# A change to a kernel

A Trainium2 kernel in Tile for eight cores. Each change is traced through the code before it is run; then its result is given, and at the end why.

## The inputs

From the reference program:

~~~python
D_MODEL = 1024
BATCH = 1
SEQ = 512
DEPTH = 1
DEC_BATCH = 1
DEC_SEQ = 1024
PAST_LEN = 128
GRID_W = 64
HEAD_DIM = 64
RMS_EPS = 1e-6
NEG_INF = -1e30
NA_HEADS = 8
NA_WIN_ROWS = 8
NA_WIN_COLS = 16
NA_COL_BLOCK = 16
NA_KEY_COLS = NA_COL_BLOCK + NA_WIN_COLS
DIFF_HEADS = 4
DIFF_Q_BLOCK = 128
DIL_PAIRS = ((128, 1), (512, 4), (2048, 16))
DIL_GROUPS = 3
DIL_HEADS = 4
DIL_Q_BLOCK = 64
A_W = NA_HEADS * HEAD_DIM
B_QK = DIFF_HEADS * 2 * HEAD_DIM
B_W = DIFF_HEADS * 2 * HEAD_DIM
C_QKV = DIL_GROUPS * DIL_HEADS * HEAD_DIM
C_W = DIL_HEADS * HEAD_DIM
N_BRANCH = 3
IN_SPLITS = (A_W, A_W, A_W, A_W, B_QK, B_QK, B_W, B_W, C_QKV, C_QKV, C_QKV, C_W, N_BRANCH * D_MODEL)
IN_WIDTH = 4 * A_W + 2 * B_QK + 2 * B_W + 3 * C_QKV + C_W + N_BRANCH * D_MODEL
kernel_name = 'hybrid_natten_diff_dilated_encoder'
_drawn_inputs = setup_float32
def setup_float32(seed: int = 0) -> dict:
    key = jax.random.key(0)
    ks = jax.random.split(key, 13)
    f32 = jnp.float32
    nrm = lambda k_, shape: jax.random.normal(k_, shape, dtype=f32)
    return {
        'x_prompt': nrm(ks[0], (BATCH, SEQ, D_MODEL)),
        'x_sample': nrm(ks[1], (DEC_BATCH, DEC_SEQ, D_MODEL)),
        'g_norm': 1.0 + 0.05 * nrm(ks[2], (DEPTH, D_MODEL)),
        'w_in': nrm(ks[3], (DEPTH, D_MODEL, IN_WIDTH)) * D_MODEL ** -0.5,
        'b_gate': 0.1 * nrm(ks[4], (DEPTH, N_BRANCH, D_MODEL)),
        'rpb': 0.1 * nrm(ks[5], (DEPTH, NA_HEADS, 2 * NA_WIN_ROWS - 1, 2 * NA_WIN_COLS - 1)),
        'lam_qk': 0.1 * nrm(ks[6], (DEPTH, 4, HEAD_DIM)),
        'g_diff': 1.0 + 0.05 * nrm(ks[7], (DEPTH, 2 * HEAD_DIM)),
        'w_br_a': nrm(ks[8], (DEPTH, A_W, D_MODEL)) * A_W ** -0.5,
        'w_br_b': nrm(ks[9], (DEPTH, B_W, D_MODEL)) * B_W ** -0.5,
        'w_br_c': nrm(ks[10], (DEPTH, C_W, D_MODEL)) * C_W ** -0.5,
        'w_out': nrm(ks[11], (DEPTH, D_MODEL, D_MODEL)) * D_MODEL ** -0.5,
        'g_final': 1.0 + 0.05 * nrm(ks[12], (D_MODEL,)),
    }
def setup_float32(seed=0):
    import zlib
    import numpy as np
    out = dict(_drawn_inputs(seed))
    spreads = {}
    factors = {'b_gate': 5.637, 'rpb': 8.0, 'g_diff': 4.317}
    for name, (base, spread) in spreads.items():
        noise = np.random.default_rng([zlib.crc32(name.encode()), seed]).standard_normal(out[name].shape)
        drawn = base * np.exp(spread * noise) if base else spread * noise
        out[name] = __import__('jax').numpy.asarray(drawn.astype(out[name].dtype))
    for name, factor in factors.items():
        out[name] = (out[name] * factor).astype(out[name].dtype)
    return out
def setup_inputs():
    return {k: jnp.asarray(v).astype(jnp.bfloat16) for k, v in setup_float32(0).items()}
~~~

## The kernel

This version passes the check below. Parts that the changes do not touch are left out, as marked.

~~~python
import numpy as np
import ml_dtypes
import concourse.bass as bass
from concourse import mybir
from concourse.libnrt import PhysicalAddress
from concourse.replica_groups import get_dma_mask_from_physical, logical_to_physical_core_id
BF = mybir.dt.bfloat16
F32 = mybir.dt.float32
F16 = mybir.dt.float16
AF = mybir.ActivationFunctionType
ALU = mybir.AluOpType
AX = mybir.AxisListType
GROUP = [list(range(8))]
NEG = -1e30
LAM_INIT = 0.2
EPS = 1e-6
def input_shard_spec():
    ax = ("core_a", "core_b", "hbm")
    return {"x_prompt": (None, ax, None), "x_sample": (None, ax, None)}
def _slopes(n):
    return 2.0 ** (-8.0 * np.arange(1, n + 1) / n)
def _table_b():
    out = np.zeros((8, 128, 1792), np.float16)
    a = np.arange(128)[:, None]
    f = np.arange(1792)[None, :]
    for c in range(8):
        out[c] = -_slopes(4)[c // 2] * np.abs(2 * a + (c % 2) - (f - 768))
    return out
# ... lines 29 to 43 left out
A_KINDS = ((0, 0, 8, 16), (0, 12, 0, 16), (8, 12, 4, 16))
A_NK = (256, 384, 384)
A_OFF = (0, 256, 640)
# ... lines 47 to 51 left out
        k0 = 4 if kind == 2 else 0
        nr = A_NK[kind] // 32
        for ci, (cb, ks) in enumerate(((0, 0), (1, 8), (3, 32))):
# ... lines 55 to 65 left out
def _sel_a():
    out = np.zeros((128, 8, 128), np.float32)
    for cb, ks in enumerate((0, 8, 24, 32)):
        for b2 in range(2):
            for rr in range(2):
                for j in range(32):
                    out[64 * rr + ks + j, cb * 2 + b2, 32 * (2 * b2 + rr) + j] = 1.0
    return out.astype(ml_dtypes.bfloat16)
C_QA, C_K0, C_KA, C_ZA, C_KB, C_QB, C_Q1, C_Q0, C_K1, C_K2, C_ZC, C_Q2, C_ZB, C_VB, C_V0, C_VA, C_V1, C_V2 = (
    0, 64, 128, 192, 256, 384, 512, 576, 640, 704, 768, 832, 896, 1024, 1152, 1216, 1280, 1344)
NW = 1408
def kernel(tc, ins, outs):
    nc = tc.nc
    spool = tc.sbuf_pool(name="const", bufs=1)
    wpool = tc.sbuf_pool(name="work", bufs=2)
    ppool = tc.psum_pool(name="ps", bufs=1)
    dpool = tc.tile_pool(name="dr", bufs=1, space=bass.MemoryType.DRAM)
    with spool as sp, wpool as wp, ppool as pp, dpool as dp:
        _body(tc, nc, ins, outs, sp, wp, pp, dp)
def _body(tc, nc, ins, outs, sp, wp, pp, dp):
    V, S, G, T, Y = nc.vector, nc.scalar, nc.gpsimd, nc.tensor, nc.sync
    load = {"v": 0.0, "s": 0.0}
    def evac(out, in_, n, scale=None, fast=False):
        cv = n * (0.6 if fast else 1.1) + 80
        cs = n * 0.87 + 110
        if load["v"] + cv <= load["s"] + cs:
            load["v"] += cv
            if scale is None:
                return V.tensor_copy(out, in_)
            return V.tensor_scalar_mul(out, in_, scale)
        load["s"] += cs
        if scale is None:
            return S.copy(out, in_)
        return S.activation(out, in_, AF.Copy, scale=scale)
    def mm_ps(shape, name, dt=F32):
        return pp.tile(shape, dt, name=name, tag="mm", bufs=2)
    with tc.block(schedule_with_timeline_sim=True):
        eps = sp.tile([128, 1], F32, name="eps")
        V.memset(eps[:], EPS)
        S.activation(eps[:], eps[:], AF.Square)
        xs = sp.tile([128, 1024], BF, name="xs", tag="xs")
        xp = sp.tile([64, 1024], BF, name="xp", tag="xp")
        Y.dma_start(out=xs[:], in_=ins["x_sample"][0])
        Y.dma_start(out=xp[:], in_=ins["x_prompt"][0])
        gn = sp.tile([128, 8], BF, name="gn")
        S.dma_start(out=gn[:], in_=ins["g_norm"][0].rearrange("(k p) -> p k", p=128))
        ident = sp.tile([128, 128], BF, name="ident")
        idt = nc.inline_tensor(np.eye(128, dtype=ml_dtypes.bfloat16), "idt")
        S.dma_start(out=ident[:], in_=idt[:, :])
        lq = sp.tile([128, 4, 64], BF, name="lq")
        S.dma_start(out=lq[:], in_=ins["lam_qk"][0:1].rearrange("o a b -> o (a b)").to_broadcast([128, 256]).rearrange("p (a b) -> p a b", a=4))
        gd = sp.tile([128, 1], BF, name="gd")
        S.dma_start(out=gd[:], in_=ins["g_diff"][0].rearrange("(p o) -> p o", o=1))
        bg = sp.tile([24, 128], BF, name="bg")
        S.dma_start(out=bg[:], in_=ins["b_gate"][0].rearrange("b (k p) -> (b k) p", p=128))
# ... lines 121 to 125 left out
        w1 = sp.tile([128, 8, 1024], BF, name="w1", tag="big3")
        w2 = sp.tile([128, 8, NW - 1024], BF, name="w2", tag="w2")
        def wc(k, col, n):
            return w1[:, k, col:col + n] if col < 1024 else w2[:, k, col - 1024:col - 1024 + n]
        def ldw(col, off, n, reg, mul):
            Y.dma_start(out=wc(slice(None), col, n), in_=win[:, :, bass.ds(reg * mul + off, n)])
        oc = lambda base, g: base + g * 256
        tabB = sp.tile([128, 1792], F16, name="tabB")
# ... lines 134 to 136 left out
        tabC = sp.tile([128, 1152], F32, name="tabC")
        tcc_ = nc.inline_tensor(_table_c(), "tabC_c")
        bias = sp.tile([128, 3, 1024], BF, name="biasA")
        selA = sp.tile([128, 8, 128], BF, name="selA", tag="selA")
        gfb = sp.tile([128, 1024], BF, name="gfb")
        mhalf = sp.tile([128, 1], F32, name="mhalf")
        V.memset(mhalf[:], -0.5)
        giS = sp.tile([128, 8, 128], BF, name="giS", tag="mTs")
        giP = sp.tile([128, 8, 64], BF, name="giP", tag="mTp")
        hS = sp.tile([128, 8, 1024], BF, name="hS", tag="big1")
        hP = sp.tile([128, 8, 512], BF, name="hP", tag="big2")
        id2 = sp.tile([128, 128], BF, name="id2")
        V.tensor_scalar_mul(id2[:], ident[:], 2.0)
        gnf = sp.tile([128, 8], F32, name="gnf")
        V.tensor_copy(gnf[:], gn[:])
        for (xt, n, gi) in ((xs, 128, giS), (xp, 64, giP)):
            ss = wp.tile([128, 1], F32, name="ss0")
            jk = wp.tile([128, 1024], BF, name="jk")
            if n == 64:
                S.activation(jk[0:n, :], xt[:], AF.Square, scale=1.0 / 32, accum_out=ss[0:n, :])
                V.tensor_scalar_add(ss[0:n, :], ss[0:n, :], EPS)
            else:
                V.tensor_tensor_reduce(out=jk[0:n, :], in0=xt[:], in1=xt[:], op0=ALU.mult, op1=ALU.add, scale=1.0 / 1024, scalar=EPS, accum_out=ss[0:n, :])
            rs = wp.tile([128, 1], F32, name="rs0")
            G.tensor_tensor(rs[0:n, :], ss[0:n, :], mhalf[0:n, :], op=ALU.pow)
            dg = wp.tile([128, 128], BF, name="dg")
            V.tensor_scalar_mul(dg[0:n, 0:n], ident[0:n, 0:n], rs[0:n, :])
            for kh in range(2):
                pt = pp.tile([128, 4, n], F32, name="pt0", tag="T", bufs=2)
                for k in range(4):
                    T.matmul(pt[:, k, :], xt[:, (4 * kh + k) * 128:(4 * kh + k + 1) * 128], dg[0:n, 0:n], start=True, stop=True)
                if kh == 0 or n == 64:
                    V.tensor_tensor(gi[:, 4 * kh:4 * kh + 4, :], pt[:], gnf[:, 4 * kh:4 * kh + 4].unsqueeze(2).to_broadcast([128, 4, n]), op=ALU.mult)
                else:
                    for k in range(4):
                        S.activation(gi[:, 4 + k, :], pt[:, k, :], AF.Copy, scale=gnf[:, 4 + k:5 + k])
        with tc.collective(replica_groups=GROUP, shared_outs=[hS[:], hP[:]], sems=3) as cc:
            for sem, ht, gi, ks in ((cc.sems[0], hS, giS, slice(0, 4)), (cc.sems[1], hS, giS, slice(4, 8)), (cc.sems[2], hP, giP, slice(0, 8))):
                inc = cc.remote_dma_broadcast_einops(ht[:, ks, :], gi[:, ks, :], remote_sem=sem, repeat="R p k t -> S p k (R t)")
                cc.wait_inc(sem, inc, acquire=[ht[:, ks, :]])
        warm = pp.tile([128, 512], F32, name="warm", tag="O", bufs=1)
        for _ in range(8):
            T.matmul(warm[:], giS[:, 0, :], giS[:, 0:4, :], start=True, stop=True)
        xrs = sp.tile([128, 1024], BF, name="xrs", tag="xs")
        xrp = sp.tile([128, 512], BF, name="xrp", tag="xp")
        for t in (selA[0:1, 0, 0:1], bias[0:1, 0, 0:1], gfb[0:1, 0:1], xrs[0:1, 0:1], xrs[64:65, 0:1], xrp[0:1, 0:1], xrp[32:33, 0:1], xrp[64:65, 0:1], xrp[96:97, 0:1]):
            G.tensor_copy(t, hS[0:1, 7, 0:1])
        V.tensor_copy(tabC[0:1, 0:1], hS[0:1, 0, 0:1])
        V.tensor_copy(tabB[0:1, 0:1], hS[0:1, 0, 0:1])
# ... lines 186 to 207 left out
        def tables_c():
            Y.dma_start(out=selA[:], in_=sA[:, :, :])
            Y.dma_start(out=bias[:], in_=mk[:, :, :])
        def tables():
            for r in range(8):
                G.dma_start(out=ub[r * 16:(r + 1) * 16, :, :], in_=band[:, :, 7 - r:23 - r, :].rearrange("p c a b -> p c (a b)"))
            for kind in range(3):
                n = A_NK[kind]
                o = 0 if kind == 2 else 128
                bv = bias[:, :, A_OFF[kind]:A_OFF[kind] + n]
                G.tensor_tensor(bv, bv, ub[:, :, o:o + n], op=ALU.add)
        ub = sp.tile([128, 3, 512], BF, name="ub", tag="recvs")
        sA = nc.inline_tensor(_sel_a(), "selA_c")
        band = sp.tile([16, 3, 23, 32], BF, name="band", tag="tg")
        def band_build():
            z = wp.tile([1, 640], BF, name="z640", bufs=1)
            V.memset(z[:], 0.0)
            rpd = dp.tile([1, 640], BF, name="rpd")
            S.dma_start(out=rpd[:], in_=z[:])
            flip = wp.tile([16, 16], BF, name="flip", bufs=1)
# ... lines 228 to 231 left out
            br = wp.tile([16, 15, 48], BF, name="br", bufs=1)
            S.dma_start(out=br[:], in_=bass.AP(tensor=rpd[:].tensor, offset=rpd[:].offset + 64 - 16, ap=[[1, 16], [31, 15], [1, 48]]))
            V.memset(band[:], 0.0)
            for lo, hi in ((0, 10), (10, 15)):
                pf = mm_ps([128, 480], "pfl")
                n = (hi - lo) * 48
                T.matmul(pf[0:16, 0:n], flip[:], br[:, lo:hi, :].rearrange("p a b -> p (a b)"), start=True, stop=True)
                pv = pf[0:16, 0:n].rearrange("p (a b) -> p a b", b=48)
                for ci in range(3):
                    V.tensor_copy(band[:, ci, 4 + lo:4 + hi, :], pv[:, :, 16 - 8 * ci:48 - 8 * ci])
        lprod = sp.tile([128, 2, 64], F32, name="lprod")
        lsum = sp.tile([128, 2], F32, name="lsum")
        V.tensor_tensor(lprod[:], lq[:, 0:4:2, :], lq[:, 1:4:2, :], op=ALU.mult)
        V.tensor_reduce(lsum[:], lprod[:], axis=AX.X, op=ALU.add)
        lexp = sp.tile([128, 2], F32, name="lexp")
        S.activation(lexp[:], lsum[:], AF.Exp)
        nlam = sp.tile([128, 1], F32, name="nlam")
        V.tensor_tensor(nlam[:], lexp[:, 1:2], lexp[:, 0:1], op=ALU.subtract)
        V.tensor_scalar_add(nlam[:], nlam[:], -LAM_INIT)
        gdf = sp.tile([128, 1], F32, name="gdf")
        V.tensor_scalar_mul(gdf[:], gd[:], 0.5 * (1.0 - LAM_INIT))
        bgf = sp.tile([128, 24], F32, name="bgf")
        pbg = pp.tile([128, 24], BF, name="pbg", tag="T", bufs=2)
        T.transpose(pbg[:], bg[:], ident[0:24, 0:24])
        V.tensor_scalar_mul(bgf[:], pbg[:], 0.5)
        sqk = sp.tile([128, 1], F32, name="sqk")
        V.memset(sqk[0:64, :], 0.125)
        V.memset(sqk[64:128, :], 1.0)
        class Seq:
            pass
        seqs = []
        for nm in ("s", "p"):
            q = Seq()
            q.nm = nm
            q.L = 1024 if nm == "s" else 512
            q.h = hS if nm == "s" else hP
            q.per = q.L // 8
            q.own = q.L // 2
# ... lines 270 to 272 left out
        def h_all(q, k, t0, n):
            return q.h[:, k, t0:t0 + n]
        def h_own(q, k, a0, n):
            return q.h[:].rearrange("p k (a two) -> p k a two", two=2)[:, k, a0:a0 + n, bass.ds(par, 1)]
        def silu(out, ps, n, p0, p1):
            th = wp.tile([128, 512], F32, name="th")
            S.activation(th[p0:p1, 0:n], ps, AF.Tanh, scale=0.5)
            V.scalar_tensor_tensor(out, th[p0:p1, 0:n], 1.0, ps, op0=ALU.add, op1=ALU.mult)
            load["v"] += n * 1.1 + 80
            load["s"] += n * 0.87 + 110
        def project(q):
            nm = q.nm
            L, own = q.L, q.own
            pack = sp.tile([128, 8 * L], BF, name="pack" + nm, tag="pack" + nm)
            pad = sp.tile([128, 4 * own], BF, name="pad" + nm)
            at = [0]
            def take(n):
                at[0] += n
                return pack[:, at[0] - n:at[0]]
            q.qak0, q.kb, q.zz = take(L), take(L), take(L)
            q.k12 = take(own)
            lo0 = at[0]
            q.qb1, q.q2p, q.q0p = take(own), take(own), take(own)
            q.zb = take(own)
            q.qb0, q.ka, q.q1p = pad[:, 0:own], pad[:, own:3 * own], pad[:, 3 * own:4 * own]
            for z in (pad[64:128, 0:own], pack[0:64, lo0:lo0 + own], pad[64:128, own:4 * own], pack[0:64, lo0 + own:lo0 + 3 * own]):
                G.tensor_copy(z[0:1, 0:1], giS[0:1, 7, 0:1])
                G.memset(z, 0.0)
            q.vb0 = take(2 * L).rearrange("p (b f) -> p b f", f=256)
            q.va = sp.tile([128, L], BF, name="va" + nm)[:].rearrange("p (g c f) -> p g c f", c=4, f=64)
            def t_all(col, fn):
                for t0 in range(0, q.L, 512):
                    ps = mm_ps([128, 512], "pj")
                    for k in range(8):
                        T.matmul(ps[:], wc(k, col, 128), h_all(q, k, t0, 512), start=(k == 0), stop=(k == 7))
                    fn(ps, t0, 512)
            def t_own(col, fn):
                n = q.own
                ps = mm_ps([128, 512], "pj")
                for k in range(8):
                    T.matmul(ps[:, 0:n], wc(k, col, 128), h_own(q, k, 0, n), start=(k == 0), stop=(k == 7))
                fn(ps, 0, n)
            def f_kaza(ps, t0, n):
                evac(q.ka[0:64, t0:t0 + n], ps[0:64, 0:n], n)
                silu(q.zz[64:128, t0:t0 + n], ps[64:128, 0:n], n, 64, 128)
            def f_zcq2(ps, t0, n):
                silu(q.zz[0:64, 0:n], ps[0:64, 0:n], n, 0, 64)
                evac(q.q2p[64:128, 0:n], ps[64:128, 0:n], n, 0.125)
            def f_qb(ps, t0, n):
                evac(q.qb0[0:64, 0:n], ps[0:64, 0:n], n, 0.125)
                evac(q.qb1[64:128, 0:n], ps[64:128, 0:n], n, 0.125)
            def f_q10(ps, t0, n):
                evac(q.q1p[0:64, 0:n], ps[0:64, 0:n], n, 0.125)
                evac(q.q0p[64:128, 0:n], ps[64:128, 0:n], n, 0.125)
            nb1 = q.own // 256
            q.nb1 = nb1
            q.v1 = sp.tile([128, 2 * nb1, 64], BF, name="v1" + nm)
            nu = q.own // 128
            q.nu = nu
            q.v2 = sp.tile([128, nu, 64], BF, name="v2" + nm)
            def proj_c12():
                t_own(C_K1, lambda ps, t0, n: evac(q.k12[:], ps[:, 0:n], n))
                t_own(C_ZC, f_zcq2)
                t_own(C_Q1, f_q10)
                vt = wp.tile([128, 512], BF, name="vt", tag="hn", bufs=2)
                t_own(C_V1, lambda ps, t0, n: evac(vt[:, 0:n], ps[:, 0:n], n))
                pt = pp.tile([128, 2 * nb1 + nu, 128], BF, name="ptv", tag="T", bufs=2)
                for c in range(2):
                    for b in range(nb1):
                        T.transpose(pt[:, c * nb1 + b, :], vt[:, 0:q.own].rearrange("p (m two) -> p m two", two=2)[:, b * 128:(b + 1) * 128, c], ident[:])
                for u in range(nu):
                    T.transpose(pt[:, 2 * nb1 + u, :], vt[:, 0:q.own].rearrange("p (n u) -> p n u", u=nu)[:, :, u], ident[:])
                evac(q.v1[:], pt[:, 0:2 * nb1, 0:64], 128 * nb1, fast=True)
                evac(q.v2[:], pt[:, 2 * nb1:, 64:128], 64 * nu, fast=True)
            def proj_qak0():
                t_all(C_QA, lambda ps, t0, n: evac(q.qak0[:].rearrange("p (b r c) -> p r b c", b=4, c=16)[:, t0 // 64:t0 // 64 + 8],
                                                   ps[:].rearrange("p (r b c) -> p r b c", b=4, c=16), n, sqk[:]))
            def proj_v():
                for b in range(q.L // 128):
                    ps = mm_ps([128, 256], "pv")
                    for k in range(8):
                        T.matmul(ps[:], h_all(q, k, b * 128, 128), wc(k, C_VB, 256), start=(k == 0), stop=(k == 7))
                    evac(q.vb0[:, b, :], ps[:], 256)
            def proj_qb():
                t_own(C_QB, f_qb)
                t_all(C_KB, lambda ps, t0, n: evac(q.kb[:, t0:t0 + n], ps[:, 0:n], n))
            def proj_zb():
                t_own(C_ZB, lambda ps, t0, n: silu(q.zb[:], ps[:, 0:n], n, 0, 128))
            def proj_a():
                t_all(C_KA, f_kaza)
                ng = q.rows // 4
                for cb in range(4):
                    ps = mm_ps([128, ng, 64], "pv")
                    for b2 in range(2):
                        T.matmul(ps[:], selA[:, cb * 2 + b2, :], q.vb0[:, b2::2, 192:256], start=(b2 == 0), stop=(b2 == 1))
                    evac(q.va[:, :, cb, :], ps[:], 64 * ng)
            q.proj_c12, q.proj_qak0, q.proj_v, q.proj_qb, q.proj_zb, q.proj_a = proj_c12, proj_qak0, proj_v, proj_qb, proj_zb, proj_a
        def softmax(ps, n, tab, m_out, l_out):
            s = wp.tile([128, 1024], F32, name="s", bufs=3)
            V.tensor_tensor_reduce(out=s[:, 0:n], in0=ps, in1=tab, op0=ALU.add, op1=ALU.max, scale=1.0, scalar=-3e38, accum_out=m_out)
            load["v"] += n * 1.05 + 130
            nmx = wp.tile([128, 1], F32, name="nmx", bufs=4)
            V.tensor_scalar_mul(nmx[:], m_out, -1.0)
            P = wp.tile([128, 1024], BF, name="P", bufs=3)
            S.activation(P[:, 0:n], s[:, 0:n], AF.Exp, bias=nmx[:], accum_out=l_out)
            load["s"] += n * 0.87 + 230
            return P
        def transp(P, n):
            nch = n // 128
            pt = pp.tile([128, 8, 128], BF, name="pt", tag="T", bufs=2)
            for j in range(nch):
                T.transpose(pt[:, j, :], P[:, j * 128:(j + 1) * 128], ident[:])
            PT = wp.tile([128, 8, 128], BF, name="PT", bufs=2)
            evac(PT[:, 0:nch, :], pt[:, 0:nch, :], n, fast=True)
            return PT
        def stages(q):
            q.hw = q.own // 8
            q.stage = sp.tile([128, 8, 3 * q.hw], BF, name="stage" + q.nm)
            q.recv = sp.tile([128, 8, 3 * q.hw], BF, name="recv" + q.nm, tag="recv" + q.nm)
            G.tensor_copy(q.stage[0:1, 0, 2 * q.hw:2 * q.hw + 1], giS[0:1, 7, 0:1])
            G.memset(q.stage[0:64, :, 2 * q.hw:3 * q.hw], 0.0)
        def unit(dst, ql, kr, n, tab, vs):
            ps = pp.tile([128, 512], F32, name="sc", tag="S", bufs=3)
            T.matmul(ps[:, 0:n], ql, kr, start=True, stop=True)
            P = softmax(ps[:, 0:n], n, tab, dst[:, 64:65], dst[:, 65:66])
            PT = transp(P, n)
            o = pp.tile([128, 64], F32, name="o", tag="O", bufs=1)
            for j in range(n // 128):
                T.matmul(o[:], PT[:, j, :], vs[j], start=(j == 0), stop=(j == n // 128 - 1))
            evac(dst[:, 0:64], o[:], 64)
        def attend_c12(q):
            nm = q.nm
            q.og = sp.tile([128, 3, q.nb, 66], F32, name="og" + nm)
            o1 = sp.tile([128, 2 * q.nb1, 66], F32, name="o1" + nm)
            o2 = sp.tile([128, q.nu, 66], F32, name="o2" + nm)
            for c in range(2):
                qv = q.q1p.rearrange("p (m two) -> p m two", two=2)[:, :, c]
                kv = q.k12.rearrange("p (m two) -> p m two", two=2)[:, :, c]
                n = q.own // 2
                for b in range(q.nb1):
                    c0 = 512 + 128 - 128 * b
                    unit(o1[:, c * q.nb1 + b, :], qv[:, b * 128:(b + 1) * 128], kv, n, tabC[:, c0:c0 + n],
                         [q.v1[:, c * q.nb1 + j, :] for j in range(q.nb1)])
            t2 = 896 if nm == "s" else 1024
            for u in range(q.nu):
                uv = lambda t: t.rearrange("p (n u) -> p n u", u=q.nu)[:, :, u]
                unit(o2[:, u, :], uv(q.q2p), uv(q.k12), 128, tabC[:, t2:t2 + 128], [q.v2[:, u, :]])
            d1 = dp.tile([q.own, 66], F32, name="d1" + nm)
            d2 = dp.tile([q.own, 66], F32, name="d2" + nm)
            for c in range(2):
                Y.dma_start(out=d1[:].rearrange("(b p two) f -> two p b f", two=2, p=128)[c], in_=o1[:, c * q.nb1:(c + 1) * q.nb1, :])
            Y.dma_start(out=d2[:].rearrange("(n u) f -> n u f", u=q.nu), in_=o2[:])
            Y.dma_start(out=q.og[:, 1, :, :], in_=d1[:].rearrange("(b p) f -> p b f", p=128))
            Y.dma_start(out=q.og[:, 2, :, :], in_=d2[:].rearrange("(b p) f -> p b f", p=128))
        def attend_c0(q):
            for i in range(q.nb):
                lo, hi = max(0, 256 * i - 128), min(q.L, 256 * i + 384)
                c0 = lo - (256 * i - 128)
                unit(q.og[:, 0, i, :], q.q0p[:, i * 128:(i + 1) * 128], q.qak0.rearrange("p (b r c) -> p r b c", b=4, c=16)[:, lo // 64:hi // 64], hi - lo, tabC[:, c0:c0 + hi - lo],
                     [q.vb0[:, j, 128:192] for j in range(lo // 128, hi // 128)])
        def merge_c(q):
            nm, nb, og = q.nm, q.nb, q.og
            M = wp.tile([128, 4], F32, name="cM")
            V.tensor_reduce(M[:, 0:nb], og[:, :, :, 64].rearrange("p g b -> p b g"), axis=AX.X, op=ALU.max)
            d = wp.tile([128, 3, 4], F32, name="cd")
            for g in range(3):
                V.tensor_tensor(d[:, g, 0:nb], og[:, g, :, 64], M[:, 0:nb], op=ALU.subtract)
            e = wp.tile([128, 3, 4], F32, name="ce")
            S.activation(e[:, :, 0:nb], d[:, :, 0:nb], AF.Exp)
            el = wp.tile([128, 3, 4], F32, name="cel")
            V.tensor_tensor(el[:, :, 0:nb], e[:, :, 0:nb], og[:, :, :, 65], op=ALU.mult)
            den = wp.tile([128, 4], F32, name="cden")
            V.tensor_reduce(den[:, 0:nb], el[:, :, 0:nb].rearrange("p g b -> p b g"), axis=AX.X, op=ALU.add)
            V.reciprocal(den[:, 0:nb], den[:, 0:nb])
            V.tensor_scalar_mul(den[:, 0:nb], den[:, 0:nb], 0.5)
            y = wp.tile([128, 4, 64], F32, name="cy")
            t = wp.tile([128, 4, 64], F32, name="ct")
            yb = sp.tile([128, nb, 128], BF, name="cyb" + nm)
            G.memset(yb[:, :, 64:128], 0.0)
            for g in range(3):
                V.tensor_tensor(e[:, g, 0:nb], e[:, g, 0:nb], den[:, 0:nb], op=ALU.mult)
                V.tensor_tensor((y if g == 0 else t)[:, 0:nb, :], og[:, g, :, 0:64], e[:, g, 0:nb].unsqueeze(2).to_broadcast([128, nb, 64]), op=ALU.mult)
                if g:
                    V.tensor_tensor((y if g == 1 else yb)[:, 0:nb, 0:64], y[:, 0:nb, :], t[:, 0:nb, :], op=ALU.add)
            load["v"] += 2500
            pt = pp.tile([128, 4, 128], BF, name="ptc", tag="T", bufs=2)
            for i in range(nb):
                T.transpose(pt[:, i, :], yb[:, i, :], ident[:])
            V.tensor_tensor(q.stage[0:64, :, q.hw:2 * q.hw], pt[0:64, 0:nb, :].rearrange("p b (s a) -> p (b s) a", a=q.hw),
                            q.zz[0:64, 0:q.own].rearrange("p (s a) -> p s a", a=q.hw), op=ALU.mult)
        yas = [sp.tile([128, 128], BF, name="ya%d" % i) for i in range(2)]
        yat = [0]
        for y in yas:
            G.memset(y[:, 0:64], 0.0)
        def attend_a(q):
            for kind, q0, k0 in (((1, 0, 0), (2, 8, 4)) if q.nm == "s" else ((0, 0, 0),)):
                n = A_NK[kind]
                nr = n // 32
                for cb in range(4):
                    ks = (0, 8, 24, 32)[cb]
                    ci = (0, 1, 1, 2)[cb]
                    ps = pp.tile([128, 512], F32, name="sc", tag="S", bufs=3)
                    ql = q.qak0[:, cb * q.rows * 16 + q0 * 16:cb * q.rows * 16 + q0 * 16 + 128]
                    kr = q.ka.rearrange("p (r c) -> p r c", c=64)[:, k0:k0 + nr, ks:ks + 32]
                    T.matmul(ps[:, 0:n], ql, kr, start=True, stop=True)
                    st = wp.tile([128, 4], F32, name="sta", bufs=4)
                    P = softmax(ps[:, 0:n], n, bias[:, ci, A_OFF[kind]:A_OFF[kind] + n], st[:, 0:1], st[:, 1:2])
                    PT = transp(P, n)
                    V.reciprocal(st[:, 2:3], st[:, 1:2])
                    V.tensor_scalar_mul(st[:, 2:3], st[:, 2:3], 0.5)
                    o = pp.tile([128, 64], F32, name="o", tag="O", bufs=1)
                    for j in range(n // 128):
                        T.matmul(o[:], PT[:, j, :], q.va[:, k0 // 4 + j, cb, :], start=(j == 0), stop=(j == n // 128 - 1))
                    y = yas[yat[0] % 2]
                    yat[0] += 1
                    evac(y[:, 64:128], o[:], 64, st[:, 2:3])
                    pt = pp.tile([128, 128], BF, name="pta", tag="T", bufs=2)
                    T.transpose(pt[:], y[:], ident[:])
                    zin = q.zz[64:128, :].rearrange("p (r c) -> p r c", c=64)[:, q0:q0 + 8, cb * 16:cb * 16 + 16]
                    hw = q.hw
                    if q.nm == "s":
                        dst = q.stage[64:128, q0 // 2:q0 // 2 + 4, hw:3 * hw].rearrange("p s (w c) -> p s w c", c=64)[:, :, :, cb * 16:cb * 16 + 16]
                        V.tensor_tensor(dst, pt[64:128, :].rearrange("p (s w c) -> p s w c", w=2, c=16), zin.rearrange("p (s w) c -> p s w c", w=2), op=ALU.mult)
                    else:
                        dst = q.stage[64:128, :, hw + cb * 16:hw + cb * 16 + 16]
                        V.tensor_tensor(dst, pt[64:128, :].rearrange("p (s c) -> p s c", c=16), zin, op=ALU.mult)
                    load["v"] += 500
        def attend_b(q, before_gate):
            L = q.L
            before_gate()
            for i in range(q.nb):
                st = wp.tile([128, 16], F32, name="stb", bufs=3)
                ss = []
                pss = {}
                for hf in range(L // 512):
                    for m in range(2):
                        ps = pp.tile([128, 512], F32, name="sc", tag="S", bufs=3)
                        pss[m, hf] = ps
                        T.matmul(ps[:], (q.qb0, q.qb1)[m][:, i * 128:(i + 1) * 128], q.kb[:, hf * 512:hf * 512 + 512], start=True, stop=True)
                        if hf == 0:
                            ss.append(wp.tile([128, 1024], F32, name="s", bufs=3))
                        f0 = 768 - 256 * i + hf * 512
                        V.tensor_tensor_reduce(out=ss[m][:, hf * 512:hf * 512 + 512], in0=ps[:], in1=tabB[:, f0:f0 + 512], op0=ALU.add, op1=ALU.max,
                                               scale=1.0, scalar=(-3e38 if hf == 0 else st[:, m:m + 1]), accum_out=st[:, m + 2 * hf:m + 2 * hf + 1])
                        load["v"] += 680
                mo = 2 * (L // 512 - 1)
                V.tensor_scalar_mul(st[:, 4:6], st[:, mo:mo + 2], -1.0)
                Ps = []
                for m in range(2):
                    P = wp.tile([128, 1024], BF, name="P", bufs=3)
                    S.activation(P[:, 0:L], ss[m][:, 0:L], AF.Exp, bias=st[:, 4 + m:5 + m], accum_out=st[:, 6 + m:7 + m])
                    load["s"] += L * 0.87 + 230
                    Ps.append(P)
                V.reciprocal(st[:, 8:10], st[:, 6:8])
                V.scalar_tensor_tensor(st[:, 10:11], st[:, 6:7], nlam[:], st[:, 9:10], op0=ALU.mult, op1=ALU.mult)
                W = wp.tile([128, 1024], BF, name="W", bufs=2)
                V.scalar_tensor_tensor(W[:, 0:L], Ps[1][:, 0:L], st[:, 10:11], Ps[0][:, 0:L], op0=ALU.mult, op1=ALU.add)
                load["v"] += L * 1.1 + 400
                PT = transp(W, L)
                o = pp.tile([128, 128], F32, name="ob", tag="O", bufs=1)
                for j in range(L // 128):
                    T.matmul(o[:], PT[:, j, :], q.vb0[:, j, 0:128], start=(j == 0), stop=(j == L // 128 - 1))
                sq = wp.tile([128, 128], F32, name="sq")
                V.tensor_scalar_mul(st[:, 14:15], st[:, 8:9], 128 ** -0.5)
                S.activation(sq[:], o[:], AF.Square, scale=st[:, 14:15], accum_out=st[:, 11:12])
                V.tensor_scalar_add(st[:, 12:13], st[:, 11:12], EPS)
                G.tensor_tensor(st[:, 12:13], st[:, 12:13], mhalf[:], op=ALU.pow)
                V.tensor_tensor(st[:, 13:14], st[:, 12:13], st[:, 8:9], op=ALU.mult)
                y = wp.tile([128, 128], BF, name="yb")
                evac(y[:], o[:], 128, st[:, 13:14])
                pt = pp.tile([128, 128], BF, name="ptb", tag="T", bufs=2)
                T.transpose(pt[:], y[:], ident[:])
                nd = 128 // q.hw
                V.scalar_tensor_tensor(q.stage[:, i * nd:(i + 1) * nd, 0:q.hw], pt[:].rearrange("p (s a) -> p s a", a=q.hw), gdf[:],
                                       q.zb[:, i * 128:(i + 1) * 128].rearrange("p (s a) -> p s a", a=q.hw), op0=ALU.mult, op1=ALU.mult)
        def exchange(q):
            with tc.collective(replica_groups=GROUP, shared_outs=[q.recv[:]], sems=1) as cc:
                (r,) = cc.sems
                inc = cc.remote_dma_broadcast_einops(q.recv[:], q.stage[:], remote_sem=r, rearrange="R p S f -> S p R f")
                cc.wait_inc(r, inc, acquire=[q.recv[:]])
            hw = q.hw
            q.a2 = sp.tile([128, 4, 2 * hw], BF, name="a2" + q.nm)
            q.c2 = sp.tile([128, 4, hw], BF, name="c2" + q.nm)
            for e in range(2):
                half = slice(64 * e, 64 * e + 64)
                Y.dma_start(out=q.a2[half, :, :], in_=q.recv[64:128, e::2, hw:3 * hw])
                Y.dma_start(out=q.c2[half, :, :], in_=q.recv[0:64, 4 * e:4 * e + 4, hw:2 * hw])
        gall = sp.tile([128, 8, 192], BF, name="gall")
        tg = sp.tile([128, 24, 192], BF, name="tg", tag="tg")
        def gates():
            V.tensor_copy(gall[:, :, 0:128].rearrange("p k (two a) -> p k a two", two=2), giS[:].rearrange("p k (a two) -> p k a two", two=2))
            V.tensor_copy(gall[:, :, 128:192].rearrange("p k (two a) -> p k a two", two=2), giP[:].rearrange("p k (a two) -> p k a two", two=2))
            wgx = sp.tile([128, 4, 8, 256], BF, name="wgx", tag="big1")
            for c in range(24):
                ps = mm_ps([128, 192], "pg")
                if c % 2 == 0:
                    if 6 <= c < 14:
                        wg = wgx[:, c // 2 - 3]
                    else:
                        wg = wp.tile([128, 8, 256], BF, name="wg", bufs=3)
                    if c < 6:
                        G.tensor_copy(wg[0:1, 0, 0:1], qs.kb[0:1, 0:1])
                    Y.dma_start(out=wg[:], in_=win[:, :, 6656 + c * 128:6656 + c * 128 + 256])
                for k in range(8):
                    T.matmul(ps[:], wg[:, k, (c % 2) * 128:(c % 2) * 128 + 128], gall[:, k, :], start=(k == 0), stop=(k == 7))
                S.activation(tg[:, c, :], ps[:], AF.Tanh, bias=bgf[:, c:c + 1], scale=0.5)
        def branches(q, wa, wb):
            hw = q.hw
            n = 2 * hw
            g0 = 0 if q.nm == "s" else 128
            per = 4
            mT = q.mT = sp.tile([128, 8, n], BF, name="mT" + q.nm, tag="mT" + q.nm)
            for grp in range(8 // per):
                pa = pp.tile([128, per, n], F32, name="pa", tag="S", bufs=3)
                pc = pp.tile([128, per, n], F32, name="pc", tag="S", bufs=3)
                pb = pp.tile([128, per, n], F32, name="pb", tag="S", bufs=3)
                for jj in range(per):
                    d = (grp * per + jj) * 128
                    for r in range(4):
                        T.matmul(pa[:, jj, :], wa[:, r, d:d + 128], q.a2[:, r, :].rearrange("p (a two) -> p two a", two=2), start=(r == 0), stop=(r == 3))
                    for r in range(2):
                        T.matmul(pc[:, jj, :], wa[:, 4 + r, d:d + 128], q.c2[:, 2 * r:2 * r + 2, :], start=(r == 0), stop=(r == 1))
                for jj in range(per):
                    d = (grp * per + jj) * 128
                    for h in range(4):
                        T.matmul(pb[:, jj, :], wb[:, h, d:d + 128], q.recv[:, 2 * h:2 * h + 2, 0:hw], start=(h == 0), stop=(h == 3))
                ms = []
                for bi, pz in enumerate((pa, pb, pc)):
                    mt = wp.tile([128, per, n], BF, name="mg%d" % bi)
                    V.scalar_tensor_tensor(mt[:], tg[:, bi * 8 + grp * per:bi * 8 + grp * per + per, g0:g0 + n], 1.0, pz[:], op0=ALU.add, op1=ALU.mult)
                    ms.append(mt)
                V.tensor_tensor(ms[0][:], ms[0][:], ms[1][:], op=ALU.add)
                V.tensor_tensor(mT[:, grp * per:(grp + 1) * per, :], ms[0][:], ms[2][:], op=ALU.add)
        def output(q, wo, gfb, gfp, xrs, xrp):
            n = 2 * q.hw
            mT = q.mT
            ssf = wp.tile([128, 4], F32, name="ssf")
            jk = wp.tile([128, 1024], BF, name="jk")
            xg = wp.tile([128, 512], F32, name="th")
            cs = (slice(0, 512), slice(512, 1024))
            def square(hf, ps):
                S.activation(jk[0:n, cs[hf]], ps, AF.Square, scale=1.0 / 32, accum_out=ssf[0:n, hf:hf + 1])
            def rstd():
                V.scalar_tensor_tensor(ssf[0:n, 2:3], ssf[0:n, 0:1], 4 * EPS, ssf[0:n, 1:2], op0=ALU.add, op1=ALU.add)
                G.tensor_tensor(ssf[0:n, 3:4], ssf[0:n, 2:3], mhalf[0:n, :], op=ALU.pow)
            if q.nm == "s":
                fo = sp.tile([128, 1024], BF, name="fos", tag="selA")
                for hf in range(2):
                    ps = mm_ps([128, 512], "pw")
                    T.matmul(ps[:], id2[:], xrs[:, cs[hf]], start=True, stop=False)
                    for k in range(8):
                        T.matmul(ps[:], mT[:, k, :], wo[:, k, cs[hf]], start=False, stop=(k == 7))
                    square(hf, ps[:])
                    if hf == 0:
                        V.tensor_tensor(xg[:], ps[:], gfb[:, cs[0]], op=ALU.mult)
                rstd()
                S.activation(fo[:, cs[0]], xg[:], AF.Copy, scale=ssf[:, 3:4])
                V.scalar_tensor_tensor(fo[:, cs[1]], ps[:], ssf[:, 3:4], gfb[:, cs[1]], op0=ALU.mult, op1=ALU.mult)
            else:
                fo = sp.tile([128, 512], BF, name="fop", tag="recvs")
                pw = mm_ps([128, 512], "pw")
                pz = [pw[64 * hf:64 * hf + 64, :] for hf in range(2)]
                for hf in range(2):
                    T.matmul(pz[hf], id2[:, 64 * hf:64 * hf + 64], xrp[:], start=True, stop=False)
                for k in range(8):
                    for hf in range(2):
                        T.matmul(pz[hf], mT[:, k, :], wo[:, k, cs[hf]], start=False, stop=(k == 7))
                S.activation(jk[:, cs[0]], pw[:], AF.Square, scale=1.0 / 32, accum_out=ssf[:, 0:1])
                for hf in range(2):
                    V.tensor_copy(ssf[64 * hf:64 * hf + 64, 1:2], ssf[64 - 64 * hf:128 - 64 * hf, 0:1])
                V.scalar_tensor_tensor(ssf[:, 2:3], ssf[:, 0:1], 4 * EPS, ssf[:, 1:2], op0=ALU.add, op1=ALU.add)
                G.tensor_tensor(ssf[:, 3:4], ssf[:, 2:3], mhalf[:], op=ALU.pow)
                V.tensor_tensor(xg[:, 0:256], pw[:, 256:512], gfp[:, 256:512], op=ALU.mult)
                V.scalar_tensor_tensor(fo[:, 0:256], pw[:, 0:256], ssf[:, 3:4], gfp[:, 0:256], op0=ALU.mult, op1=ALU.mult)
                S.activation(fo[:, 256:512], xg[:, 0:256], AF.Copy, scale=ssf[:, 3:4])
            return fo
        def deliver():
            quarters = [slice(256 * c, 256 * c + 256) for c in range(4)]
            evs = sp.tile([128, 8, 1024], BF, name="evs", tag="big1")
            evp = sp.tile([128, 8, 512], BF, name="evp", tag="packp")
            with tc.collective(replica_groups=GROUP, shared_outs=[evs[:], evp[:]], sems=6) as cc:
                for q in (qs, qp):
                    fo = fos if q is qs else output(q, *big[2:])
                    if q is qs:
                        parts = [(lambda r, c=c: evs[:, r, c], fo[:, c], sem) for c, sem in zip(quarters, cc.sems)]
                    else:
                        parts = [(lambda r, h=h: evp[h, r, :], fo[h, :], sem) for h, sem in ((slice(0, 64), cc.sems[4]), (slice(64, 128), cc.sems[5]))]
                    for arm in tc.SwitchCoreId([mybir.EngineType.Pool]):
                        rank = arm.logical % 8
                        phys = [logical_to_physical_core_id(arm.logical - rank + c, arm.node_id_4) for c in range(8)]
                        to = PhysicalAddress.from_phys(phys[0], node_id=arm.node_id_4)
                        masks = [get_dma_mask_from_physical(p, phys[0]) for p in phys]
                        arrive = sum(bin(m).count("1") for m in masks[1:])
                        for ev, src, sem in parts:
                            if rank:
                                cc.remote_dma(ev(rank), src, remote_sem=sem, pid=to.pnc, routing_id=to.rid, dma_engine_mask=masks[rank])
                        if rank == 0:
                            if q is qs:
                                cc.wait_entry_barrier(synchronizes=[])
                            for ev, src, sem in parts:
                                cc.wait_inc(sem, arrive, acquire=[ev(slice(1, 8))])
                    S.copy((evs if q is qs else evp)[:, 0, :], fo[:])
                    with tc.If(pid == 0):
                        if q is qs:
                            out = outs[1][0].rearrange("(r a two) d -> two a r d", r=8, two=2)
                            for c in quarters:
                                for two in range(2):
                                    Y.dma_start(out=out[two][:, :, c], in_=evs[two * 64:(two + 1) * 64, :, c])
                        else:
                            out = outs[0][0].rearrange("(r a two) (hf d) -> hf two a r d", r=8, two=2, hf=2)
                            for hf in range(2):
                                for two in range(2):
                                    o = 64 * hf + two * 32
                                    Y.dma_start(out=out[hf, two], in_=evp[o:o + 32, :, :])
        def big_weights():
            wa = sp.tile([128, 6, 1024], BF, name="wa", tag="big3")
            Y.dma_start(out=wa[:, 0:4, :], in_=ins["w_br_a"][0].rearrange("(k p) c -> p k c", p=128))
            for e in range(2):
                Y.dma_start(out=wa[64 * e:64 * e + 64, 4:6, :], in_=ins["w_br_c"][0, 128 * e:128 * e + 128, :].rearrange("(k p) c -> p k c", p=64))
            wb = sp.tile([128, 4, 1024], BF, name="wb", tag="big2")
            Y.dma_start(out=wb[:], in_=ins["w_br_b"][0].rearrange("(k p) c -> p k c", p=128))
            wo = sp.tile([128, 8, 1024], BF, name="wo", tag="packs")
            V.tensor_copy(wo[0:1, 0, 0:1], tg[0:1, 6, 0:1])
            Y.dma_start(out=wo[:], in_=ins["w_out"][0].rearrange("(k p) c -> p k c", p=128))
            Y.dma_start(out=gfb[:], in_=ins["g_final"].rearrange("(o d) -> o d", o=1).to_broadcast([128, 1024]))
            gfp = sp.tile([128, 512], BF, name="gfp", tag="w2")
            for hf in range(2):
                Y.dma_start(out=gfp[64 * hf:64 * hf + 64, :], in_=ins["g_final"][hf * 512:hf * 512 + 512].rearrange("(o d) -> o d", o=1).to_broadcast([64, 512]))
            src = ins["x_sample"][0].rearrange("(a two) d -> two a d", two=2)
            for two in range(2):
                Y.dma_start(out=xrs[two * 64:two * 64 + 64, :], in_=src[two])
            src = ins["x_prompt"][0].rearrange("(a two) (hf d) -> hf two a d", two=2, hf=2)
            for hf in range(2):
                for two in range(2):
                    Y.dma_start(out=xrp[64 * hf + two * 32:64 * hf + two * 32 + 32, :], in_=src[hf, two])
            return wa, wb, wo, gfb, gfp, xrs, xrp
        qs, qp = seqs
        stages(qs)
        stages(qp)
        project(qs)
        project(qp)
        qs.proj_qb()
        tables_c()
        band_build()
        tables()
        qs.proj_v()
        attend_b(qs, qs.proj_zb)
        qs.proj_c12()
        attend_c12(qs)
        qs.proj_qak0()
        attend_c0(qs)
        qs.proj_a()
        attend_a(qs)
        qp.proj_qb()
        qp.proj_v()
        merge_c(qs)
        exchange(qs)
        qp.proj_c12()
        attend_c12(qp)
        attend_b(qp, qp.proj_zb)
        qp.proj_qak0()
        qp.proj_a()
        attend_a(qp)
        attend_c0(qp)
        merge_c(qp)
        exchange(qp)
        gates()
        big = big_weights()
        branches(qs, *big[0:2])
        fos = output(qs, *big[2:])
        branches(qp, *big[0:2])
    deliver()
~~~

## The check

Each version is built for the chip and then run in the instruction-level simulator with its race detector on. The run must end, and the outputs must be finite and agree with the reference within bounds. A version can fail by a data race, a semaphore race, a deadlock, NaN or inf, wrong values, a read of memory that it has not written, or a refusal by the build. The simulator fills memory that was never written with NaN and refuses most reads of bytes that still belong to an earlier tile. Tile gives a tile its slot at its first write; tiles of one tag take their slots in the order in which the code first writes them, while other ready work may be reordered; a deadlock over slots is found when the kernel is built.

## Change 1, to the kernel above

~~~diff
--- before.py
+++ after.py
@@ -174,9 +174,9 @@
             for sem, ht, gi, ks in ((cc.sems[0], hS, giS, slice(0, 4)), (cc.sems[1], hS, giS, slice(4, 8)), (cc.sems[2], hP, giP, slice(0, 8))):
                 inc = cc.remote_dma_broadcast_einops(ht[:, ks, :], gi[:, ks, :], remote_sem=sem, repeat="R p k t -> S p k (R t)")
                 cc.wait_inc(sem, inc, acquire=[ht[:, ks, :]])
-        warm = pp.tile([128, 512], F32, name="warm", tag="O", bufs=1)
+        obank = pp.tile([128, 4, 128], F32, name="obank", tag="O", bufs=1)
         for _ in range(8):
-            T.matmul(warm[:], giS[:, 0, :], giS[:, 0:4, :], start=True, stop=True)
+            T.matmul(obank[:].rearrange("p a b -> p (a b)"), giS[:, 0, :], giS[:, 0:4, :], start=True, stop=True)
         xrs = sp.tile([128, 1024], BF, name="xrs", tag="xs")
         xrp = sp.tile([128, 512], BF, name="xrp", tag="xp")
         for t in (selA[0:1, 0, 0:1], bias[0:1, 0, 0:1], gfb[0:1, 0:1], xrs[0:1, 0:1], xrs[64:65, 0:1], xrp[0:1, 0:1], xrp[32:33, 0:1], xrp[64:65, 0:1], xrp[96:97, 0:1]):
@@ -257,6 +257,17 @@
         sqk = sp.tile([128, 1], F32, name="sqk")
         V.memset(sqk[0:64, :], 0.125)
         V.memset(sqk[64:128, :], 1.0)
+        ring = {"o": 0, "t": 0}
+        def o_slot(w):
+            ring["o"] += 1
+            return obank[:, ring["o"] % 4, 0:w]
+        tbank = [pp.tile([128, 8, 128], BF, name="tbank%d" % i, tag="T", bufs=2) for i in range(2)]
+        def t_slot(n):
+            if n > 4:
+                ring["t"] += ring["t"] % 2
+            at = ring["t"] % 4
+            ring["t"] += 2 if n > 4 else 1
+            return tbank[at // 2][:, 4 * (at % 2):4 * (at % 2) + n, :]
         class Seq:
             pass
         seqs = []
@@ -336,7 +347,7 @@
                 t_own(C_Q1, f_q10)
                 vt = wp.tile([128, 512], BF, name="vt", tag="hn", bufs=2)
                 t_own(C_V1, lambda ps, t0, n: evac(vt[:, 0:n], ps[:, 0:n], n))
-                pt = pp.tile([128, 2 * nb1 + nu, 128], BF, name="ptv", tag="T", bufs=2)
+                pt = t_slot(2 * nb1 + nu)
                 for c in range(2):
                     for b in range(nb1):
                         T.transpose(pt[:, c * nb1 + b, :], vt[:, 0:q.own].rearrange("p (m two) -> p m two", two=2)[:, b * 128:(b + 1) * 128, c], ident[:])
@@ -379,7 +390,7 @@
             return P
         def transp(P, n):
             nch = n // 128
-            pt = pp.tile([128, 8, 128], BF, name="pt", tag="T", bufs=2)
+            pt = t_slot(nch)
             for j in range(nch):
                 T.transpose(pt[:, j, :], P[:, j * 128:(j + 1) * 128], ident[:])
             PT = wp.tile([128, 8, 128], BF, name="PT", bufs=2)
@@ -396,10 +407,10 @@
             T.matmul(ps[:, 0:n], ql, kr, start=True, stop=True)
             P = softmax(ps[:, 0:n], n, tab, dst[:, 64:65], dst[:, 65:66])
             PT = transp(P, n)
-            o = pp.tile([128, 64], F32, name="o", tag="O", bufs=1)
+            o = o_slot(64)
             for j in range(n // 128):
-                T.matmul(o[:], PT[:, j, :], vs[j], start=(j == 0), stop=(j == n // 128 - 1))
-            evac(dst[:, 0:64], o[:], 64)
+                T.matmul(o, PT[:, j, :], vs[j], start=(j == 0), stop=(j == n // 128 - 1))
+            evac(dst[:, 0:64], o, 64)
         def attend_c12(q):
             nm = q.nm
             q.og = sp.tile([128, 3, q.nb, 66], F32, name="og" + nm)
@@ -455,7 +466,7 @@
                 if g:
                     V.tensor_tensor((y if g == 1 else yb)[:, 0:nb, 0:64], y[:, 0:nb, :], t[:, 0:nb, :], op=ALU.add)
             load["v"] += 2500
-            pt = pp.tile([128, 4, 128], BF, name="ptc", tag="T", bufs=2)
+            pt = t_slot(4)
             for i in range(nb):
                 T.transpose(pt[:, i, :], yb[:, i, :], ident[:])
             V.tensor_tensor(q.stage[0:64, :, q.hw:2 * q.hw], pt[0:64, 0:nb, :].rearrange("p b (s a) -> p (b s) a", a=q.hw),
@@ -480,22 +491,22 @@
                     PT = transp(P, n)
                     V.reciprocal(st[:, 2:3], st[:, 1:2])
                     V.tensor_scalar_mul(st[:, 2:3], st[:, 2:3], 0.5)
-                    o = pp.tile([128, 64], F32, name="o", tag="O", bufs=1)
+                    o = o_slot(64)
                     for j in range(n // 128):
-                        T.matmul(o[:], PT[:, j, :], q.va[:, k0 // 4 + j, cb, :], start=(j == 0), stop=(j == n // 128 - 1))
+                        T.matmul(o, PT[:, j, :], q.va[:, k0 // 4 + j, cb, :], start=(j == 0), stop=(j == n // 128 - 1))
                     y = yas[yat[0] % 2]
                     yat[0] += 1
-                    evac(y[:, 64:128], o[:], 64, st[:, 2:3])
-                    pt = pp.tile([128, 128], BF, name="pta", tag="T", bufs=2)
-                    T.transpose(pt[:], y[:], ident[:])
+                    evac(y[:, 64:128], o, 64, st[:, 2:3])
+                    pt = t_slot(1)[:, 0, :]
+                    T.transpose(pt, y[:], ident[:])
                     zin = q.zz[64:128, :].rearrange("p (r c) -> p r c", c=64)[:, q0:q0 + 8, cb * 16:cb * 16 + 16]
                     hw = q.hw
                     if q.nm == "s":
                         dst = q.stage[64:128, q0 // 2:q0 // 2 + 4, hw:3 * hw].rearrange("p s (w c) -> p s w c", c=64)[:, :, :, cb * 16:cb * 16 + 16]
-                        V.tensor_tensor(dst, pt[64:128, :].rearrange("p (s w c) -> p s w c", w=2, c=16), zin.rearrange("p (s w) c -> p s w c", w=2), op=ALU.mult)
+                        V.tensor_tensor(dst, pt[64:128].rearrange("p (s w c) -> p s w c", w=2, c=16), zin.rearrange("p (s w) c -> p s w c", w=2), op=ALU.mult)
                     else:
                         dst = q.stage[64:128, :, hw + cb * 16:hw + cb * 16 + 16]
-                        V.tensor_tensor(dst, pt[64:128, :].rearrange("p (s c) -> p s c", c=16), zin, op=ALU.mult)
+                        V.tensor_tensor(dst, pt[64:128].rearrange("p (s c) -> p s c", c=16), zin, op=ALU.mult)
                     load["v"] += 500
         def attend_b(q, before_gate):
             L = q.L
@@ -529,21 +540,21 @@
                 V.scalar_tensor_tensor(W[:, 0:L], Ps[1][:, 0:L], st[:, 10:11], Ps[0][:, 0:L], op0=ALU.mult, op1=ALU.add)
                 load["v"] += L * 1.1 + 400
                 PT = transp(W, L)
-                o = pp.tile([128, 128], F32, name="ob", tag="O", bufs=1)
+                o = o_slot(128)
                 for j in range(L // 128):
-                    T.matmul(o[:], PT[:, j, :], q.vb0[:, j, 0:128], start=(j == 0), stop=(j == L // 128 - 1))
+                    T.matmul(o, PT[:, j, :], q.vb0[:, j, 0:128], start=(j == 0), stop=(j == L // 128 - 1))
                 sq = wp.tile([128, 128], F32, name="sq")
                 V.tensor_scalar_mul(st[:, 14:15], st[:, 8:9], 128 ** -0.5)
-                S.activation(sq[:], o[:], AF.Square, scale=st[:, 14:15], accum_out=st[:, 11:12])
+                S.activation(sq[:], o, AF.Square, scale=st[:, 14:15], accum_out=st[:, 11:12])
                 V.tensor_scalar_add(st[:, 12:13], st[:, 11:12], EPS)
                 G.tensor_tensor(st[:, 12:13], st[:, 12:13], mhalf[:], op=ALU.pow)
                 V.tensor_tensor(st[:, 13:14], st[:, 12:13], st[:, 8:9], op=ALU.mult)
                 y = wp.tile([128, 128], BF, name="yb")
-                evac(y[:], o[:], 128, st[:, 13:14])
-                pt = pp.tile([128, 128], BF, name="ptb", tag="T", bufs=2)
-                T.transpose(pt[:], y[:], ident[:])
+                evac(y[:], o, 128, st[:, 13:14])
+                pt = t_slot(1)[:, 0, :]
+                T.transpose(pt, y[:], ident[:])
                 nd = 128 // q.hw
-                V.scalar_tensor_tensor(q.stage[:, i * nd:(i + 1) * nd, 0:q.hw], pt[:].rearrange("p (s a) -> p s a", a=q.hw), gdf[:],
+                V.scalar_tensor_tensor(q.stage[:, i * nd:(i + 1) * nd, 0:q.hw], pt.rearrange("p (s a) -> p s a", a=q.hw), gdf[:],
                                        q.zb[:, i * 128:(i + 1) * 128].rearrange("p (s a) -> p s a", a=q.hw), op0=ALU.mult, op1=ALU.mult)
         def exchange(q):
             with tc.collective(replica_groups=GROUP, shared_outs=[q.recv[:]], sems=1) as cc:
@@ -734,11 +745,11 @@
         qp.proj_a()
         attend_a(qp)
         attend_c0(qp)
-        merge_c(qp)
-        exchange(qp)
         gates()
         big = big_weights()
         branches(qs, *big[0:2])
         fos = output(qs, *big[2:])
+        merge_c(qp)
+        exchange(qp)
         branches(qp, *big[0:2])
     deliver()
~~~

### Trace

1. Hunks in order.
 - `warm` becomes `obank`, [128,4,128] fp32, tag "O", bufs=1, 2048 bytes, kept as one tile.
 - New `ring`, `o_slot(w)`, two `tbank` tiles [128,8,128] bf16 on tag "T", bufs=2, and `t_slot(n)`.
 - `ptv`, `pt`, `ptc`, `pta` and `ptb` become slices of `tbank`; `o` (unit and attend_a) and `ob` become slices of `obank`.
 - In attend_a and attend_b, operands lose `[:]` and `pt[64:128, :]` becomes `pt[64:128]`.
 - `merge_c(qp)` and `exchange(qp)` move below `gates()`, `big_weights()`, `branches(qs)` and `output(qs)`.

2. PSUM space. Tags are mm 2, T 2, O 1, S 3, which makes 8 banks. `obank` is 4·128·4 = 2048 bytes; `tbank` is 8·128·2 = 2048 bytes. Each is exactly one bank, so the total stays at 8. The warm matmul writes 512 columns through the "(a b)" view, one full bank, as before.

3. `o_slot` arithmetic. The counter goes 1, 2, 3, 4, 5, giving slots 1, 2, 3, 0, 1. Widths are 64 or 128, inside the 128-column slot. The result is a 2-D [128,w] view, matching the moving widths of `vs[j]` (64) and `q.vb0[:, j, 0:128]` (128).

4. `t_slot` arithmetic.
 - In attend_b(qs), i=0: n=8, t=0, at=0, tbank0[0:8], t=2. Then n=1: at=2, tbank1[0:1], t=3.
 - i=1: n=8, t rounds 3 to 4, at=0, tbank0; t=6; the n=1 call lands on tbank1[0:1], t=7. The trips at i=2 and i=3 repeat this.
 - proj_c12(qs): n = 2·2+4 = 8, t=15 rounds to 16, at=0, tbank0[0:8], t=18. Units of c=0 and c=1 have n=256, nch=2: at=2 gives tbank1[0:2], at=3 gives tbank1[4:6], then at=0 and at=1 give tbank0[0:2] and [4:6].
 - proj_c12(qp): n = 2+2 = 4. The merge_c calls use n=4 and read `0:nb` with nb 4 or 2.
 - For n>4 the rounded counter is even, so at%2 is 0 and the range ends at or below 8. For n≤4 it ends at most at 4+4=8. No slice leaves the tile.

5. Is every read slice written first? `ptv` entries 0..2·nb1−1 and 2·nb1..2·nb1+nu−1 are all transposed before the two evacs. `transp` writes 0..nch−1 and reads the same. merge_c writes and reads nb entries. Closed by those loops.

6. Slots on tag "T". Before `tbank` come four `pt0` tiles and `pbg`, all with finite last reads (`gi` multiplies, `bgf`). The `tile()` calls for `tbank` take no slot; the first write is in attend_b(qs), after `pbg` is read. No printed tile takes tag "T" after that, so two permanent holders of two slots starve nobody. Lines of band_build are left out; whatever they allocate is written before attend_b, hence ahead of `tbank`. On tag "O" no tile but `obank` remains.

7. Accumulation in a shared bank. The Trainium skill's PSUM page says a `first_mm` matmul clears the written bits of the entire 2 KiB bank over its quadrants, leaving data. Can slot 2's `start=True` fall inside slot 1's open group? In program order each group is a contiguous `for j` loop ending in stop, and no code opens a second `obank` group inside it. A finished group keeps its data when the bits are cleared, so a late evac reads correct sums.

8. Could the scheduler interleave two groups? Group A's matmuls share one `PT`, evacuated by one instruction. The differing operands are `vb0[:, j]`, written by proj_v, which precedes attend_b; the next row's group needs its own scores, two exps, W, eight transposes and an evac. Also, TensorE instructions on one bank of one tile are kept in queue order by the bank tracker. For attend_c0 and attend_a the values come from earlier projections. An interleave would need B's `PT` ready while a piece of A's values is not, despite that piece's projection being written earlier. It looks remote, but it is the chief residual doubt.

9. The T banks: transposes clear bits and overwrite, and no accumulating group lives in `tbank`. The PSUM page's pair rule for 2-byte transposes is met: 128-element runs, even length, starting at multiples of 256 bytes.

10. Bank conflicts. PE may now want slot 2 while ScalarE or VectorE reads slot 1 of the same bank, a case the PSUM page calls an error. Both accesses belong to one tile, `obank` or one `tbank`, and Tile serialises same-bank pairs of different engines within a tensor. The cost is overlap, not correctness. ScalarE versus VectorE reads of two slots fall under the same tracking. Reuse of a slot after four turns is an ordinary write after read on the same bytes.

11. View legality. `t_slot(1)[:, 0, :]` is [128,128]; `pt[64:128]` leaves the second axis whole, and the rearranges (s w c) = 4·2·16 and (s c) = 8·16 both give 128. `pt[:, 2 * nb1:, 64:128]` on a view is plain slicing. VectorE ops still have one PSUM input each (`pt`); the other is `zz`, `zb` or similar in SBUF.

12. The move: who loses a slot before merge_c(qp) reads it? It reads `q.og`, `q.zz` (packp) and `yb`, and writes `stage`. `wgx` takes big1 from hS, `wa` big3 from w1, `wb` big2 from hP, `wo` packs, `gfp` w2, `mTs` giS, `fos` selA. The qp projections and proj_a, the last readers of hP, w1, w2 and selA, remain above `gates()`. `packp` is retaken only by `evp` in deliver. `recvp` has no other tenant; `recvs` is retaken by `fop` in deliver, after branches(qs).

13. Does anything between read exchange(qp)'s products? branches(qs) reads `qs.a2`, `qs.c2` and `qs.recv`; `gates()` reads giS, giP and `qs.kb`. `qp.a2` and `qp.c2` are first read in branches(qp), still after the exchange, and `qp.recv` is first read by the DMAs inside exchange(qp) itself. `output(qs)` does not touch them.

14. Collectives keep one order on all eight cores: gather, qs, qp, deliver, with their own sems and waits. No wait was removed. On the S tag, branches(qs) frees three banks by its multiplies; merge_c uses none. The moved `load["v"] += 2500` steers no later `evac`, since gates, branches and output call none. Closed.

15. Weighing: no certain fault appears. The riskiest new access is the `start=True` matmul into `obank` beside other slots. It is closed by the contiguous `for j` loops, TensorE queue order and the same-tensor bank tracking. Left-out lines 186 to 207 remain unseen. The forecast is a pass.

Verdict before the run: it passes the check (chance of passing: 82 in 100).

### Result

The version passed the check.

## Why change 1 passed

A near version deadlocked:

~~~text
concourse.bass_interp.DeadlockException: Deadlock detected!
Tile wa_1675 (needed by I-1676, InstDMACopy from kernel.py::700) is waiting for a slot of tag 'big3' of pool 'const' (bufs=1); all of that tag's slots are held by w1_127.
Tile wb_1679 (needed by I-1680, InstDMACopy from kernel.py::704) is waiting for a slot of tag 'big2' of pool 'const' (bufs=1); all of that tag's slots are held by hP_141.
Tile pj_1828 (needed by I-1829, InstMatmult from kernel.py::324) is waiting for a slot of tag 'mm' of pool 'ps' (bufs=2); all of that tag's slots are held by pw_1801, pw_1813.
If the tiles on a line above must be live at the same time, raise bufs= for their tag or give some of them another tag.
[cut]
~~~

From that version to this one:

~~~diff
--- before.py
+++ after.py
@@ -740,14 +740,14 @@
         exchange(qs)
         qp.proj_c12()
+        attend_c12(qp)
+        attend_b(qp, qp.proj_zb)
         qp.proj_qak0()
         qp.proj_a()
-        attend_c12(qp)
+        attend_a(qp)
+        attend_c0(qp)
         gates()
         big = big_weights()
         branches(qs, *big[0:2])
         fos = output(qs, *big[2:])
-        attend_b(qp, qp.proj_zb)
-        attend_a(qp)
-        attend_c0(qp)
         merge_c(qp)
         exchange(qp)
~~~

The easiest place to break is the set of slots `big_weights()` takes over. `wa` shares tag "big3" with `w1`, and `wb` shares "big2" with `hP`. Both tags have one slot, so `wa` and `wb` cannot be written until every reader of `w1` and `hP` is done.

One reader is hidden: `attend_b(qp, qp.proj_zb)` calls `before_gate()`. That runs `t_own(C_ZB, ...)`, reading columns 896 to 1023, all in `w1`, against `hP`. The passing version calls it above `gates()`, so only `merge_c(qp)` and `exchange(qp)` cross the slot takeover. They read `og`, `zz` and `stage` and write `stage`, `recv`, `a2` and `c2`, none on those two tags.

The near version ran `attend_b(qp, qp.proj_zb)` after `output(qs, *big[2:])`. Its message shows the cycle: `wa_1675` waits on `w1_127`, `wb_1679` on `hP_141`, and `pj_1828` on "mm" slots held by `pw_1801` and `pw_1813`. In that order of calls the only `pj` tile written after a `pw` tile is the one of `proj_zb`, and the two `pw` tiles before it are those of `output(qs)`, which need `mT` from `branches(qs)`, which needs `wa` and `wb`. The deciding rule, slots of one tag served in order of first write, comes from the check's text; the message confirms the holders.

In the shared banks each `for j` group closes in program order before the next is written, and Tile serialises two engines on one bank of a tensor.

The trace in hindsight. The forecast was right. Step 12 decided it: the last readers of `hP`, `w1`, `w2` and `selA` stay above `gates()`. It covered the reader inside `attend_b` only under "the qp projections", without naming `proj_zb`; step 15 ranked `obank` as riskiest, while the near run broke on the slots. On step 8: the bank tracker serialises two different engines, and two TensorE instructions on one bank of one tile get queue order only.

Step 8 left a doubt about interleaved groups in `obank`. Taken alone, its argument from which operands are ready makes an interleave unlikely and does not exclude it. The pass shows no harmful interleave in the built schedule, and does not say which mechanism prevented it. Step 6 rested on left-out `band_build` lines and step 15 left lines open; the pass shows they do no harm in the simulator. No run on a chip is shown.

To carry over. When work is moved past the first write of a tile that reuses a one-slot tag, list every reader of the old tenant, including those reached through a callback such as `before_gate()`, and check that each stands before that write.
